# A change to a kernel

A Trainium2 kernel in raw Bass. Each change is traced through the code before it is run; then its result is given, and at the end why.

## The inputs

From the reference program:

~~~python
D_MODEL = 1024
BATCH = 1
SEQ = 256
DEPTH = 1
MLA_HEADS = 4
QK_NOPE = 128
QK_ROPE = 64
V_HEAD = 128
Q_LORA = 256
KV_LORA = 256
QK_HEAD = QK_NOPE + QK_ROPE
MLA_WIDTH = MLA_HEADS * V_HEAD
HG_HEADS = 4
HG_DK = 128
HG_DV = 128
HG_FDIM = HG_HEADS * HG_DK
HG_WIDTH = HG_HEADS * HG_DV
CHUNK = 64
D_MIX = MLA_WIDTH + HG_WIDTH
D_FF = -(-8 * D_MODEL // (3 * 256)) * 256
PLE_DIM = 256
ROPE_THETA = 10000.0
EPS = 1e-6
Q_BLOCK = 128
IN_SIZES = (Q_LORA, KV_LORA, QK_ROPE, HG_FDIM, HG_FDIM, HG_FDIM, HG_WIDTH, HG_WIDTH)
D_IN = sum(IN_SIZES)
IN_SPLITS = tuple(int(v) for v in np.cumsum(IN_SIZES)[:-1])
HEAD_DIM = 64
MOBA_HEADS = 8
FOX_HEADS = 8
A_WIDTH = MOBA_HEADS * HEAD_DIM
B_WIDTH = FOX_HEADS * HEAD_DIM
ROPE_DIM = HEAD_DIM // 4
ROPE_THETA_2 = 500000.0
MOBA_BLOCK = 256
MOBA_TOPK = 3
MOBA_Q_CHUNK = 64
FORGET_BIAS_CENTER = 3.0
PEER_HEADS = 8
PEER_NKEYS = 128
PEER_NEXPERTS = PEER_NKEYS * PEER_NKEYS
PEER_KEY_DIM = 256
PEER_HALF = PEER_KEY_DIM // 2
def setup_inputs(seed=0):
    out = dict(first_inputs(seed))
    for name, value in second_inputs(seed + 1).items():
        if name != "x":
            out[name + "_2"] = value
    return out
def setup_inputs(seed=0):
    import zlib
    import numpy as np
    out = dict(_drawn_inputs(seed))
    spreads = {}
    factors = {'g_qa': 5.759,
     'g_kva': 4.327,
     'g_qn': 5.474,
     'g_kn': 6.151,
     'lb_param': 5.772,
     'g_ple': 3.817,
     'norm_mix_g_2': 4.812,
     'norm_ffn_g_2': 14.702,
     'norm_final_g_2': 8.003}
    for name, (base, spread) in spreads.items():
        noise = np.random.default_rng([zlib.crc32(name.encode()), seed]).standard_normal(out[name].shape)
        drawn = base * np.exp(spread * noise) if base else spread * noise
        out[name] = __import__('jax').numpy.asarray(drawn.astype(out[name].dtype))
    for name, factor in factors.items():
        out[name] = (out[name] * factor).astype(out[name].dtype)
    return out
~~~

## The kernel

This version passes the check below. Parts that the changes do not touch are left out, as marked.

~~~python
from contextlib import ExitStack
import numpy as np
import concourse.bass as bass
from concourse import mybir
DT = mybir.dt
F = DT.float32
FR = DT.float32r
U32 = DT.uint32
ALU = mybir.AluOpType
ACT = mybir.ActivationFunctionType
AX = mybir.AxisListType.X
EPS = 1e-6
RAW, SPL = 4, 4
LOOK = 3
LAST = 4
FFT = 22
NE = 128
NP, NB = 47, 5
ORDER = list(range(NE - NP, NE)) + list(range(NE - NP - 1, -1, -1))
# ... lines 20 to 55 left out
        self.sem, self.n = sem, 0
    def up(self, instruction):
        instruction.then_inc(self.sem, 1)
        self.n += 1
        return self.n
# ... lines 61 to 65 left out
def two(a, n):
    return slice(a * n, a * n + a)
def program(nc, I, out):
    with ExitStack() as ctx:
        sems = {}
        def S(name):
            if name not in sems:
                sems[name] = ctx.enter_context(nc.semaphore("s_" + name))
            return sems[name]
        units = plan()
        index = {u: n for n, u in enumerate(units)}
        def nth(*unit):
            return index[unit]
# ... lines 79 to 93 left out
        st = sb("st", [128, 64])
# ... lines 95 to 103 left out
        B = [ctx.enter_context(nc.psum_tensor(f"bank{i}", [128, 512], F)) for i in range(8)]
# ... lines 105 to 251 left out
        h6 = sb("h6", [128, 2, 1024], F, GT0)
        sq6 = sb("sq6", [128, 2, 1024], F, GT0 + 8192)
        M = Area(R0, GT0 + 1024 * (NE - NP))
# ... lines 255 to 259 left out
        eq = sb("eq", [128, 2, 8, 16, 16], F, QH)
        SS = M.p
        ss = M("ss", [128, 2, 16, 128])
        s2 = M("s2", [128, 4, 128])
        sv = M("sv", [128, 2, 16, 16])
        si = M("si", [128, 2, 16, 16], U32)
        sif = M("sif", [128, 2, 16, 16])
        cand = M("cand", [128, 8, 112])
        bst = M("bst", [128, 2, 8, 16])
        pos_ = M("pos_", [128, 2, 8, 16], U32)
        PA = M.p
        pa = M("pa", [128, 4, 8, 16], U32)
        paf = M("paf", [128, 2, 4, 8, 16])
        ij = M("ij", [128, 2, 2, 8, 16])
        sm5 = M("sm5", [128, 16])
        tq = M("tq", [128, 2, 512])
        qs = [(sb(f"qsh{i}", [128, 1024], FR, a), sb(f"qsl{i}", [128, 1024], FR, b))
              for i, (a, b) in enumerate(((SS, SS + 4096), (SS + 8192, SS + 12288), (QH + 8192, QH + 12288),
                                          (QH + 4096, PA)))]
        Q0 = nth("T", "w_peer_q_2", 0, 512, 0)
        def parts_of(u):
            return qs[u - Q0] if Q0 <= u < Q0 + 4 else (wh[u % SPL], wl[u % SPL])
        def freed_by(u):
            if Q0 <= u < Q0 + 4:
                return Q0 - 8
            return u - (8 if Q0 + 4 <= u < Q0 + 8 else SPL) + 1
        def turned_at(t, i):
            if t == 4:
                return (0, 2, 1, 3)[i], (0, 2, 1, 3)[i]
            return (i if t in (1, 5) else 4 + i), i
        def tile(m):
            return 1 - m // 4, m % 2, m % 4 // 2, 128 * (m % 4 // 2 + 1)
        def parts_until(m):
            return 6 * (m // 4) + (0, 1, 2, 4)[m % 4]
        def built(n):
            return 4 * min(max(0, n - NP - 1), 64)
        def of_expert(n):
# ... lines 297 to 302 stand in the diff
            def fetch(dst, src, name):
                e.dma_start(dst, src).then_inc(S("in_" + name), 16)
            def weights(n):
                for u in range(loaded[0], n):
                    if u >= RAW:
                        e.wait_ge(S("lo"), u - RAW + 1)
                    e.dma_start(raw[u % RAW][:, :], I["wts"][u]).then_inc(S(f"raw{u % RAW}"), 16)
                loaded[0] = n
            loaded = [0]
            xi = I["x"].rearrange("a (q p) d -> p (a q) d", q=2)
            def fetch_x(q):
                for n in range(2):
                    c = two(512, n)
                    fetch(x[:, q, c], xi[:, q, c], f"x{q}{n}")
            fetch(grow[:, :], I["g_mix"], "g0")
            fetch_x(0)
            weights(2)
            fetch_x(1)
            weights(RAW)
            fetch(posi[:, :], I["positions"], "small")
            fetch(ifq[:, :], I["invf"], "small")
            fetch(lb[:, :, :], I["lb"], "small")
            fetch(gqa[:, :], I["g_qkva"], "small")
            fetch(gqk[:, :], I["g_qkn"], "small")
            fetch(gqkr[:, :, :], I["g_qkr"], "small")
            fetch(goutb[:, :], I["g_hgo"], "small")
            weights(nth("D", "w_o", 6))
            e.wait_ge(S("PT_ps"), 4)
            e.wait_ge(S("pv"), 2)
            fetch(gb2[:, :], I["g_ffn"], "ffn")
            fetch(ptok[:, :, :], I["p"].rearrange("a b (q p) d -> p (a b q) d", q=2), "ffn")
            weights(nth("E", "w_gate", 512))
            e.wait_ge(S("done"), nth("D", "w_o", 7) + 1)
            fetch(gpc[:, :], I["g_ple"], "later")
            fetch(gb4[:, :], I["norm_mix_g_2"], "later")
            fetch(wf[:, :, :], I["w_f"], "later")
            fetch(bf[:, :], I["b_forget_2"], "later")
            fetch(cs2[:, :, :, :], I["cs2"], "later")
            weights(nth("D", "w_out_2", 3))
            for w in range(2):
                e.wait_ge(S(f"b_lo{w}"), 2)
            fetch(gb5[:, :], I["norm_ffn_g_2"], "peer")
            fetch(sk[:, :, :], I["sk"], "peer")
            weights(nth("E", "w_peer_q_2", 1024))
            e.wait_ge(S("x"), 16)
            fetch(I["spill"], x[:, :, :], "spill")
            weights(nth("D", "peer_expert_v_2", ORDER[20]))
            e.wait_ge(S("G_ps"), 64)
            e.wait_ge(S("in_spill"), 16)
            fetch(x[:, :, :], I["spill"], "end")
# ... lines 353 to 368 stand in the diff
            def signal(instruction, name):
                ended[name] = ended.get(name, 0) + 1
                prev[0] = name
                instruction.then_inc(S(name), 1)
            def one_by_one():
                if prev[0]:
                    e.wait_ge(S(prev[0]), ended[prev[0]])
            def fill(o, v, name="pool"):
                one_by_one()
                signal(e.memset(o, v), name)
            def keep(o, op, v, pattern, mult, name="pool", base=0):
                one_by_one()
                signal(e.affine_select(out=o, in_=o, compare_op=op, fill=v, base=base, pattern=pattern,
                                       channel_multiplier=mult), name)
            def root(o, ms, made, n, name):
                e.wait_ge(S(made), n)
                one_by_one()
                signal(e.tensor_tensor(o, ms, mhalf[:, 0:o.free_size()], ALU.pow), name)
            def product(o, a, b, name, op=ALU.mult):
                one_by_one()
                signal(e.tensor_tensor(o, a, b, op), name)
            def norm(t):
                for q in range(2):
                    root(st[:, 4 + q:5 + q], st[:, 2 + q:3 + q], "ms", 2 * t + q + 1, "rs")
            fill(mhalf[:, :], -0.5)
            fill(ident[:, :], 0.0)
            keep(ident[:, :], ALU.not_equal, 1.0, [[-1, 128]], 1, "const")
            fill(qTr[:, :, :], 0.0)
            fill(kdz[:, :, :, :, :], 0.0)
            norm(0)
            fill(msk[:, :], 1.0)
            fill(msk[:, 0:1025:64], 0.0, "const")
            fill(MF[:, :, :], 1.0)
            keep(MF[:, 0, :], ALU.is_ge, 0.0, [[1, 128]], -1)
            keep(MF[:, 1, :], ALU.is_ge, 0.0, [[-1, 128]], 1)
            fill(MF[0:64, 0, 64:128], 0.0)
            fill(MF[64:128, 1, 0:64], 0.0, "const")
            fill(qz[:, :, :, :], 0.0, "const")
            root(st[:, 12:16], st[:, 40:44], "ms_1", 1, "rs_1")
# ... lines 408 to 410 left out
            for i in (1, 0):
                root(st[:, 32 + 8 * i:40 + 8 * i], st[:, 48 + 8 * i:56 + 8 * i], "ms_1", 3 - i, "rs_1")
# ... lines 413 to 442 left out
        def vector(e):
# ... lines 444 to 457 left out
            def mean(o, s, squares, n, count, made):
                e.wait_ge(S(squares), n)
                e.tensor_scalar(o, s, 1.0 / count, EPS, ALU.mult, ALU.add).then_inc(S(made), 1)
            def norm_mean(t, q):
                mean(st[:, 2 + q:3 + q], st[:, q:q + 1], "sq", 2 * t + q + 1, 1024, "ms")
            def half_sums(t, q):
                e.wait_ge(S("sq"), 2 * t + q + 1)
                e.tensor_scalar(st[:, 2 + q:3 + q], st[:, q:q + 1], st[:, 6 + q:7 + q], EPS, ALU.add,
                                ALU.add).then_inc(S("ms"), 1)
            def norm_scale(t, q, o, g):
# ... lines 468 to 470 left out
                for n in range(2):
# ... lines 472 to 474 left out
                    e.scalar_tensor_tensor(out=o[:, q, c], in0=x[:, q, c], scalar=st[:, 4 + q:5 + q],
                                           in1=g[:, c] if t else B[2 + n][:, :], op0=ALU.mult,
                                           op1=ALU.mult).then_inc(S("h"), 1)
            def turn_low(t, i):
                q, j = i // 2, i % 2
                o = (slice(None), slice(4 * j, 4 * j + 4), slice(128 * q, 128 * q + 128))
# ... lines 481 to 485 left out
            half_sums(0, 0)
# ... lines 487 to 491 left out
            half_sums(0, 1)
# ... lines 493 to 506 left out
            n = own.up(e.tensor_scalar(an2[:, :, 1, :], ang[:, :, 0, :], 0.15915494309189535, 0.25, ALU.mult, ALU.add))
            for v in (12582912.0, -12582912.0):
                e.wait_ge(own.sem, n)
                n = own.up(e.tensor_scalar(an2[:, :, :, :], an2[:, :, :, :], v, None, ALU.add))
            for c in (6.28125, 0.0019350051879882812, 3.019916050561733e-07):
                e.wait_ge(own.sem, n)
                n = own.up(e.scalar_tensor_tensor(out=ang[:, :, :, :], in0=an2[:, :, :, :], scalar=-c,
                                                  in1=ang[:, :, :, :], op0=ALU.mult, op1=ALU.add))
            e.wait_ge(own.sem, n)
            n = own.up(e.tensor_scalar(ang[:, :, 1, :], ang[:, :, 1, :], 1.5707963267948966, None, ALU.add))
# ... lines 517 to 527 left out
            n = own.up(e.tensor_tensor(lb1[:, :, :], lb[:, 0:2, :], lb[:, 2:4, :], ALU.add))
# ... lines 529 to 533 left out
            n_lb = own.up(e.tensor_scalar(lb2[:, :, :], lb1[:, :, :], -1.0, 1.0, ALU.mult, ALU.add))
# ... lines 535 to 540 left out
            mean(st[:, 40:44], st[:, 6:10], "sq_1", 4, 256, "ms_1")
# ... lines 542 to 544 left out
            for n in (0, 2, 1, 3):
                c = cq[:, n // 2, two(256, n % 2)]
                e.scalar_tensor_tensor(out=c, in0=c, scalar=st[:, 12 + n:13 + n], in1=gqa[:, two(256, n % 2)],
                                       op0=ALU.mult, op1=ALU.mult).then_inc(S("scaled"), 1)
            low(8)
            def gate(n):
# ... lines 551 to 555 left out
                e.tensor_scalar(f, f, lb2[:, d, i:i + 1], lb1[:, d, i:i + 1], ALU.mult, ALU.add).then_inc(S("f"), 1)
                e.wait_ge(S("f"), n + 1)
                e.tensor_scalar(kk[:, d, i, :], f, -1.0, 1.0, ALU.mult, ALU.add).then_inc(S("k"), 1)
# ... lines 559 to 576 left out
            def scan(d):
                b = sg[:, d, :, :].rearrange("p h t -> p (h t)")
                e.wait_ge(S("lf"), d + 1)
                if d == 0:
                    e.wait_ge(S("const"), 2)
                    e.tensor_tensor_scan(b, msk[:, 0:1024], b, 0.0, ALU.mult, ALU.add).then_inc(S("b"), 1)
                else:
                    e.tensor_tensor_scan(b[:, ::-1], msk[:, 1:1025][:, ::-1], b[:, ::-1], 0.0, ALU.mult,
                                         ALU.add).then_inc(S("b"), 1)
# ... lines 586 to 610 left out
            def states(d, i):
# ... lines 612 to 618 left out
                for c in steps:
# ... lines 620 to 624 left out
                    t = e.scalar_tensor_tensor(out=St[:, i, c + step, :], in0=St[:, i, c, :],
                                               scalar=dls[d][:, 4 * i + c:4 * i + c + 1], in1=p,
                                               op0=ALU.mult, op1=ALU.add)
# ... lines 628 to 639 left out
            def turned_by_angle(i, x1, x2, o, a, b, spread, made=None):
                for z, op in enumerate((ALU.subtract, ALU.add)):
# ... lines 642 to 660 left out
            def headed(i):
                s, o = st[:, 16 + 8 * i:24 + 8 * i], st[:, 48 + 8 * i:56 + 8 * i]
                if i:
                    mean(o, s, "sq_1", 12, 192, "ms_1")
                else:
                    e.wait_ge(S("sq_1"), 20)
                    e.tensor_scalar(o, s, 1.0, EPS * 192, ALU.mult, ALU.add).then_inc(S("ms_1"), 1)
            def keys_scaled(n):
# ... lines 669 to 671 left out
                e.tensor_tensor(k8, k8, bc(st[:, 40:48], 2, 128), ALU.mult).then_inc(S("scaled"), 1)
                e.tensor_tensor(kr4[:, :, :, :], bc(rk[:, :, :], 2, 4),
                                bc(st[:, 40:48].rearrange("p (q h) -> p q h", q=2), 3, 64), ALU.mult).then_inc(S("rope"), 1)
# ... lines 675 to 683 left out
            def top_score(n):
# ... lines 685 to 690 left out
                e.scalar_tensor_tensor(out=nm[:, q, 2 * hp:2 * hp + 2], in0=mx[:, q, 2 * hp:2 * hp + 2], scalar=-1.0,
                                       in1=st[:, 32 + n * 2:34 + n * 2], op0=ALU.mult, op1=ALU.mult).then_inc(S("nm"), 1)
# ... lines 693 to 704 left out
            def mixed_low(i, q):
                c = slice(128 * q, 128 * q + 128)
# ... lines 707 to 790 left out
            def out_mean(q):
                mean(dls[1][:, two(4, q)], st[:, 48 + 4 * q:52 + 4 * q], "sq_1", 24 + 4 * q, 128, "ms_1")
# ... lines 793 to 807 left out
            def add_x(last, after, q, base=0):
# ... lines 809 to 812 left out
                for n in range(2):
                    xs = x[:, q, two(512, n)]
                    e.tensor_tensor(xs, B[base + 2 * q + n][:, :], xs, ALU.add).then_inc(S("x"), 1)
# ... lines 816 to 836 left out
            for f in range(FFT):
# ... lines 838 to 840 left out
                if f < FFT - 1:
                    for i, s in enumerate((g, lo2[:, 1, :])):
                        e.wait_ge(S("lows"), 2 * f + i + 1)
                        e.tensor_tensor(s, B[b + i][:, 0:256], lo2[:, i, :], ALU.add).then_inc(S("sums"), 1)
# ... lines 845 to 878 left out
            def gated_in(q):
                for n in range(2):
# ... lines 881 to 885 left out
                    e.tensor_tensor(h2[:, q, c], h2[:, q, c], ppg[:, q, c], ALU.add).then_inc(S("h"), 1)
# ... lines 887 to 895 left out
            for q in range(2):
                for n in range(2):
# ... lines 898 to 900 left out
                    e.tensor_tensor(x[:, q, c], x[:, q, c], sgt[:, q, c], ALU.add).then_inc(S("x"), 1)
# ... lines 902 to 908 left out
            for q in range(2):
                e.wait_ge(S("rs"), 7 + q)
                e.tensor_scalar(dg[:, q, :], ident[:, :], st[:, 4 + q:5 + q], None, ALU.mult).then_inc(S("dg"), 1)
# ... lines 912 to 936 left out
            e.tensor_scalar(fl[:, :], fl[:, :], bf[:, 0:1], None, ALU.add).then_inc(S("f_dve"), 1)
# ... lines 938 to 941 left out
            e.tensor_scalar(f2[:, :], f2[:, :], 1.0, None, ALU.add).then_inc(S("f_dve"), 1)
# ... lines 943 to 947 left out
            n = own.up(e.scalar_tensor_tensor(out=fl[:, :], in0=f2[:, :], scalar=8.0, in1=fl[:, :], op0=ALU.mult,
                                              op1=ALU.add))
            e.wait_ge(S("const"), 6)
            e.wait_ge(own.sem, n)
            e.tensor_tensor_scan(cc[:, :], one8[0:72, :], fl[:, :], 0.0, ALU.mult, ALU.add).then_inc(S("f_dve"), 1)
# ... lines 953 to 956 left out
            def masked(m):
# ... lines 958 to 960 left out
                for p in range(q + 1):
                    e.wait_ge(S("score"), parts_until(m) + p + 1)
                    n = 2 if q else 4
                    e.tensor_tensor(scs[m % 4][:, n * p:n * p + n, 0:K],
                                    B[4 + (p if q else g)][:, :].rearrange("p (n k) -> p n k", n=n),
                                    bc(cmk[:, 256 - K:256], 1, n), ALU.add).then_inc(S("masked"), 1)
# ... lines 967 to 986 left out
            def branch_low(w, q):
                o = (slice(None), slice(4 * w, 4 * w + 4), slice(128 * q, 128 * q + 128))
# ... lines 989 to 991 left out
            def rotary(i, q):
# ... lines 993 to 1007 left out
                e.tensor_tensor(x2, rd2[:, :, :], re2[:, :, :], ALU.add).then_inc(S("rot"), 1)
            def gate_out(i):
# ... lines 1010 to 1012 left out
                for q in range(2):
                    e.tensor_scalar(dst[:, q, n0:n0 + 512], B[2 * (i % 2) + q][:, :], st[:, 4 + q:5 + q], None,
# ... lines 1015 to 1093 left out
            def merge(n):
                e.wait_ge(S("done"), nth("T", "w_branch_a_2", 512 * n, 512, 1) + 1)
                c = two(512, n)
                for q in range(2):
# ... lines 1098 to 1100 left out
                    e.tensor_tensor(sga[:, q, c], sga[:, q, c], sgb[:, q, c], ALU.add).then_inc(S("merged"), 1)
# ... lines 1102 to 1117 left out
            half_sums(4, 0)
# ... lines 1119 to 1123 left out
            half_sums(4, 1)
# ... lines 1125 to 1129 left out
            def sixteen(stage, jobs):
                n = own.n
                for i, (s, tmp, v, k) in enumerate(jobs):
# ... lines 1133 to 1136 left out
                    elif stage == 1:
                        own.up(e.max_index(k[:, 0:8], v[:, 0:8], s))
                    elif stage == 2:
                        own.up(e.match_replace(tmp, v[:, 0:8], s, -3.0e38))
                    elif stage == 3:
# ... lines 1142 to 1158 left out
            def pairs(q):
# ... lines 1160 to 1162 left out
                own.up(e.tensor_tensor(cand[:, :, 0:64].rearrange("p h (a b) -> p h a b", b=16),
                                       bc(v[:, :, 0, 0:4], 3, 16), bc(v[:, :, 1, :], 2, 4), ALU.add))
                n = own.up(e.tensor_tensor(cand[:, :, 64:112].rearrange("p h (a b) -> p h a b", b=4),
                                           bc(v[:, :, 0, 4:16], 3, 4), bc(v[:, :, 1, 0:4], 2, 12), ALU.add))
# ... lines 1167 to 1170 left out
            def ranks(q):
                p_, f = pos_[:, q, :, :], paf[:, q, :, :, :]
                e.wait_ge(own.sem, own.n)
                for k, (v, op) in enumerate(((4, ALU.logical_shift_right), (2, ALU.logical_shift_right),
# ... lines 1175 to 1179 left out
                n = own.up(e.tensor_scalar(f[:, 1, :, :], f[:, 1, :, :], -12.0, None, ALU.add))
# ... lines 1181 to 1189 left out
                n = own.up(e.tensor_tensor(f[:, 1, :, :], f[:, 2, :, :], f[:, 3, :, :], ALU.add))
                e.wait_ge(own.sem, n)
            def at_rank(q, a):
# ... lines 1193 to 1203 left out
                t = e.tensor_reduce(ij[:, a, q, :, :], eq[:, a, :, :, :], AX, ALU.add)
# ... lines 1205 to 1214 left out
            def gain_sum(q):
                b3, c8 = bst[:, q, :, :], sm5[:, 8 * q:8 * q + 8]
                e.wait_ge(S("ss"), 8 + q + 1)
                n = own.up(e.tensor_reduce(c8, b3, AX, ALU.add))
# ... lines 1219 to 1244 left out
            def one_hots(c):
# ... lines 1246 to 1252 left out
                if c % 2 == 0:
                    for k in range(4):
                        a = slice(4 * c + k, 4 * c + k + 1)
# ... lines 1256 to 1261 left out
                    e.tensor_tensor(g[:, 0:c], g[:, 0:c], ga[n % 4][:, 0:c], ALU.mult).then_inc(S("gated_2"), 1)
            def summed(n):
                u = us[n % 2][:, :]
                e.wait_ge(S("u_out"), n - NP)
                e.tensor_tensor(u, B[2 + n % 4][:, 0:256], u, ALU.add).then_inc(S("u_sum"), 1)
            low(nth("U", ORDER[NP]) + 2)
            for c in range(NB - 1):
                one_hots(c)
            for c in range(64):
                n = NP + 1 + c
                summed(n)
                low(nth("U", ORDER[n]) + 2)
                if c + NB - 1 < 64:
                    one_hots(c + NB - 1)
                gated(n)
                v = B[(0, 1, 6, 7)[c % 4]][:, :].rearrange("p (t i) -> p i t", t=4)
                g = gates[:, NE - 1 - n:NE, two(4, c)]
                e.wait_ge(S("gelu"), n + 1)
                e.wait_ge(S("G_out"), c + 1)
                e.tensor_tensor(g, v[:, NE - 1 - n:NE, :], g, ALU.mult).then_inc(S("G"), 1)
            def low_of(n):
                e.wait_ge(S("ah"), FFT + n + 1)
                a, b = of_expert(n)
                e.tensor_tensor(b, gates[:, ORDER[n], :], a.bitcast(F), ALU.subtract).then_inc(S("al"), 1)
            for n in range(NP + 65, NE - 2):
                summed(n)
                low(nth("U", ORDER[n]) + 2)
                gated(n)
                if n in (NE - 6, NE - 5):
                    low_of(n - NE + 6)
            for n in range(NE):
                low(nth("D", "peer_expert_v_2", ORDER[n]) + LOOK)
                if n + 2 < NE:
                    low_of(n + 2)
                if n in (1, 2):
                    summed(NE - 3 + n)
                    gated(NE - 3 + n)
# ... lines 1299 to 1308 stand in the diff
            half_sums(5, 0)
            add_end(0)
            norm_scale(5, 0, h6, gb6)
# ... lines 1312 to 1321 stand in the diff
                for u in range(highs[0], min(n + 1, len(units))):
                    e.wait_ge(S(f"raw{u % RAW}"), 16 * (u // RAW + 1))
                    if u >= SPL:
                        e.wait_ge(S("done"), freed_by(u))
                    if units[u][1] == "w_ple_gate":
                        k = units[u][2]
                        if k == 0:
                            e.wait_ge(S("in_later"), 80)
                        e.activation(wh[u % SPL][:, :], raw[u % RAW][:, :], ACT.Copy,
                                     scale=gpc[:, k:k + 1]).then_inc(S("hi"), 1)
                        continue
                    e.activation(parts_of(u)[0][:, :], raw[u % RAW][:, :], ACT.Copy).then_inc(S("hi"), 1)
                highs[0] = max(highs[0], n + 1)
            highs = [0]
            def copy(o, i):
                return e.activation(o, i, ACT.Copy)
            def half_squares(t, q, o):
                for n in range(2):
                    if t == 0:
                        e.wait_ge(S(f"in_x{q}{n}"), 16)
                    else:
                        e.wait_ge(S("x"), (12 if t == 4 else 16) + 2 * q + n + 1)
                    c = two(512, n)
                    a = e.activation(o[:, q, c], x[:, q, c], ACT.Square, scale=0.03125,
                                     accum_out=st[:, 6 * n + q:6 * n + q + 1])
                a.then_inc(S("sq"), 1)
            def norm_square(t, q, o):
                e.wait_ge(S("x"), (0, 2, 6, 10, 14, 18)[t] + 2 * q)
                e.activation(o[:, q, :], x[:, q, :], ACT.Square, accum_out=st[:, q:q + 1]).then_inc(S("sq"), 1)
            def turn_high(t, i):
                q, j = i // 2, i % 2
                b, n = turned_at(t, i)
                e.wait_ge(S("hT_ps"), 4 * t + n + 1)
                copy(hTh[:, 4 * j:4 * j + 4, 128 * q:128 * q + 128],
                     B[b][:, :].rearrange("p (k t) -> p k t", k=4)).then_inc(S("hT_hi"), 1)
            half_squares(0, 0, h)
            high(0)
# ... lines 1359 to 1361 left out
            half_squares(0, 1, h)
# ... lines 1363 to 1372 left out
            for n in (0, 1, 2, 3):
                e.wait_ge(S("cq"), n // 2 + 1)
                e.activation(sql[:, n, :], cq[:, n // 2, two(256, n % 2)], ACT.Square,
                             accum_out=st[:, 6 + n:7 + n]).then_inc(S("sq_1"), 1)
# ... lines 1377 to 1393 left out
            def head_squares(a, i):
# ... lines 1395 to 1402 left out
                for k in range(8):
                    e.activation(sqm[:, k, :], a8[:, k, :], ACT.Square,
                                 accum_out=st[:, 16 + 8 * i + k:17 + 8 * i + k]).then_inc(S("sq_1"), 1)
# ... lines 1406 to 1408 left out
            def nope_out(i, q):
                e.wait_ge(S("nope_ps"), 2 * i + q + 1)
                e.wait_ge(S("in_small"), 112)
                e.activation((qTn, kTn)[i][:, :, 128 * q:128 * q + 128],
                             B[(2, 6)[q] if i else 0][:, :].rearrange("p (h t) -> p h t", h=4), ACT.Copy,
                             scale=gqk[:, i:i + 1]).then_inc(S("nope"), 1)
            def rope_out(q):
                c = slice(128 * q, 128 * q + 128)
# ... lines 1417 to 1432 left out
            def from_middle(d):
# ... lines 1434 to 1437 left out
                e.activation(e2[:, :], t1[:, :], ACT.Exp, scale=-1.0).then_inc(S("e12"), 1)
            def to_end(d):
# ... lines 1440 to 1442 left out
                e.activation(e3[:, :], t1[:, :], ACT.Exp, scale=-1.0).then_inc(S("e4"), 1)
            def probs(n):
                q, hp = n // 2, n % 2
                e.wait_ge(S("nm"), n + 1)
                for a in range(2):
                    i = 2 * hp + a
                    t = e.activation(P[:, q, i, :], B[6 + hp][:, 256 * a:256 * a + 256], ACT.Exp,
                                     scale=st[:, 32 + 4 * q + i:33 + 4 * q + i],
                                     bias=nm[:, q, i:i + 1], accum_out=sm[:, q, i:i + 1])
# ... lines 1452 to 1455 left out
            def k_decayed_out(d, q):
# ... lines 1457 to 1459 left out
                elif q == 0:
# ... lines 1461 to 1550 left out
            for n in range(8):
                if n % 4 == 0:
                    e.wait_ge(S("o"), 3 + n // 4)
                e.activation(t1[:, two(128, n)], B[4 + n // 4][:, two(128, n % 4)], ACT.Square,
                             accum_out=st[:, 48 + n:49 + n]).then_inc(S("sq_1"), 1)
# ... lines 1556 to 1617 left out
            def gates_out(q):
# ... lines 1619 to 1623 left out
                for n in range(2):
                    e.activation(sgt[:, q, two(512, n)], B[2 * q + n][:, :], ACT.Sigmoid,
                                 scale=st[:, 4 + q:5 + q]).then_inc(S("ple_sig"), 1)
# ... lines 1627 to 1643 left out
            def t_out(n0, dst, made, b):
                e.wait_ge(S("done"), nth("T", "w_in_2", n0, 512, 3) + 1)
                e.wait_ge(S("rs"), 8)
                for q in range(2):
                    e.activation(dst[:, q, :], B[b + q][:, :], ACT.Copy, scale=st[:, 4 + q:5 + q]).then_inc(S(made), 1)
# ... lines 1649 to 1655 left out
            e.activation(f2[:, :], f2[:, :], ACT.Exp, scale=-1.0).then_inc(S("f_act"), 1)
# ... lines 1657 to 1662 left out
            def probs2(m):
                K = tile(m)[3]
                e.wait_ge(S("top"), m + 1)
                for n in range(4):
                    s, c = scs[m % 4][:, n, 0:K], 4 * m + n
                    t = e.activation(s, s, ACT.Exp, scale=0.125, bias=nm2[:, c:c + 1], accum_out=sm2[:, c:c + 1])
# ... lines 1669 to 1676 left out
            def rotary_out(i, q):
                v = B[6][:, :].rearrange("p (r t) -> p r t", r=4)
                c = slice(128 * q, 128 * q + 128)
# ... lines 1680 to 1763 left out
            half_squares(4, 0, h5)
# ... lines 1765 to 1767 left out
            half_squares(4, 1, h5)
# ... lines 1769 to 1785 left out
            for n in range(4, 16):
# ... lines 1787 to 1789 left out
                elif n in (5, 8, 12):
# ... lines 1791 to 1825 left out
            def one_hots(c):
# ... lines 1827 to 1831 left out
                for k in range(4):
                    t = 4 * c + k
                    i = own.up(e.activation(oi[m][:, k, :], iota[:, :], ACT.Abs, scale=-1.0, bias=iT[:, t:t + 1]))
                for k in range(4):
                    t = 4 * c + k
                    e.wait_ge(own.sem, i - 3 + k)
                    e.activation(oi[m][:, k, :], oi[m][:, k, :], ACT.Relu, scale=-2.0,
                                 bias=gT[:, t:t + 1]).then_inc(S("oi_act"), 1)
            for c in range(NB - 1):
                one_hots(c)
            gelu(NP)
            for c in range(64):
                n = NP + 1 + c
                block_out(n)
                if c + NB - 1 < 64:
                    one_hots(c + NB - 1)
                gelu(n)
                v = B[(0, 1, 6, 7)[c % 4]][:, :].rearrange("p (t i) -> p i t", t=4)
                e.wait_ge(S("G_ps"), c + 1)
                copy(gates[:, 0:NE - 1 - n, two(4, c)], v[:, 0:NE - 1 - n, :]).then_inc(S("G_out"), 1)
            def high_of(n):
                if n == 0:
                    e.wait_ge(S("G"), 64)
                elif n >= NP + 2:
                    e.wait_ge(S("gated_2"), n - NP - 1)
                if 2 <= n < 10:
                    e.wait_ge(S("done"), nth("U", ORDER[NE - 1]) + 1)
                elif n >= 10:
                    e.wait_ge(S("done"), nth("D", "peer_expert_v_2", ORDER[n - 8]) + 1)
                copy(of_expert(n)[0], gates[:, ORDER[n], :]).then_inc(S("ah"), 1)
            for n in range(NP + 65, NE - 2):
                block_out(n)
                gelu(n)
                if n in (NE - 6, NE - 5):
                    high_of(n - NE + 6)
            for n in range(NE):
                high(nth("D", "peer_expert_v_2", ORDER[n]) + LOOK)
                if n + 2 < NE:
                    high_of(n + 2)
                if n in (1, 2):
# ... lines 1872 to 1881 stand in the diff
            def begin(unit):
                n = nth(*unit)
                assert n == started[0], (unit, units[started[0]])
                started[0] += 1
                e.wait_ge(S("lo"), n + 1)
                return parts_of(n)
            started = [0]
            def unit_E(unit, o, turned=None):
                wh_, wl_ = begin(unit)
                for k in range(8):
                    c = two(128, k)
                    if turned is not None and k in (0, 4):
                        e.wait_ge(S("hT_lo"), 4 * turned + 3 + k // 4)
                    mm(o, wh_[:, c], hTh[:, k, :], k == 0, False)
                    mm(o, wh_[:, c], hTl[:, k, :], False, False)
                    t = mm(o, wl_[:, c], hTh[:, k, :], False, k == 7)
                t.then_inc(S("done"), 1)
            def unit_M(unit, bank, turned=None):
                wh_, wl_ = begin(unit)
                for k in range(8):
                    c = two(128, k)
                    if turned is not None and k in (0, 4):
                        e.wait_ge(S("hT_lo"), 4 * turned + 3 + k // 4)
                    if k == 7:
                        mm(bank[:, 0:256], wl_[:, c], hTh[:, k, :], False, False)
                    t = mm(bank[:, :], wh_[:, c], hTb[:, :, k, :], k == 0, k == 7)
                    if k < 7:
                        mm(bank[:, 0:256], wl_[:, c], hTh[:, k, :], False, False)
                t.then_inc(S("done"), 1)
            def part_T(held, bank, xh, xl, k0, width, q, first, last):
                for k in range(2):
                    c, s = slice(512 * k, 512 * k + width), two(128, q)
                    mm(bank[:, 0:width], xh[:, k0 + k, s], held[0][:, c], first and k == 0, False)
                    mm(bank[:, 0:width], xh[:, k0 + k, s], held[1][:, c], False, False)
                    t = mm(bank[:, 0:width], xl[:, k0 + k, s], held[0][:, c], False, last and k == 1)
                return t
            def unit_T(unit, banks, xh, xl, k0, width, first, last, turned=None):
                held = begin(unit)
                for q in range(2):
                    if turned is not None:
                        e.wait_ge(S("hT_lo"), 4 * turned + 2 * q + 1 + k0 // 4)
                    t = part_T(held, banks[q], xh, xl, k0, width, q, first, last)
                t.then_inc(S("done"), 1)
            def unit_K(unit, o):
                wh_, wl_ = begin(unit)
                for k in range(8):
                    c = two(64, k)
                    mm(o, wh_[:, c], hTh[:, k, :], k == 0, False)
                    mm(o, wh_[:, c], hTl[:, k, :], False, False)
                    t = mm(o, wl_[:, c], hTh[:, k, :], False, k == 7)
                t.then_inc(S("done"), 1)
            def part_D(held, xh, xl, base, q, first, last):
                s = two(128, q)
                for a, b, f, z in ((xh, held[0], first, False), (xh, held[1], False, False), (xl, held[0], False, last)):
                    for n in range(2):
                        t = mm(B[base + 2 * q + n][:, :], a[:, s], b[:, two(512, n)], f, z)
                return t
            def unit_D(unit, xh, xl, base, first, last, half=False):
                held = begin(unit)
                for q in range(2):
                    t = part_D(held, xh, xl, base, q, first, last)
# ... lines 1943 to 1961 left out
            for n in range(2):
                mm(B[2 + n][:, :], one1[:, :], grow[:, two(512, n)], True, True).then_inc(S("g_ps"), 1)
# ... lines 1964 to 1976 left out
            def gate(n):
# ... lines 1978 to 1980 left out
                elif n in (4, 5):
# ... lines 1982 to 2000 left out
            def heads_turned(a, i, q):
# ... lines 2002 to 2008 left out
                elif q == 1:
# ... lines 2010 to 2019 left out
            def score(n):
# ... lines 2021 to 2026 left out
                for a in range(2):
                    i = 2 * hp + a
                    o = B[6 + hp][:, two(256, a)]
                    mm(o, qTn[:, i, two(128, q)], kTn[:, i, :], True, False)
                    p = mm(o, qTr[:, i, two(128, q)], kTr[:, hp, :], False, True)
# ... lines 2032 to 2041 left out
            def attend(q):
                e.wait_ge(S("PT0"), q + 1)
                e.wait_ge(S("PT1"), q + 1)
                for i in range(4):
                    for kc in range(2):
                        p = mm(B[6][:, two(128, i)], PT[:, q, kc, i, :], va[:, kc, i, :], kc == 0, kc == 1)
                p.then_inc(S("pv"), 1)
            def inner(d, q):
# ... lines 2050 to 2053 left out
                elif d == 1:
                    e.wait_ge(S("St"), 4)
                for i in range(4):
                    c = slice(256 * i + 128 * q, 256 * i + 128 * q + 128)
                    p = mm(B[3][:, two(128, i)], e2[:, c], e1[:, c], True, True)
                p.then_inc(S("A_ps"), 1)
            def k_turned(d, q):
# ... lines 2061 to 2063 left out
                elif q == 1:
                    e.wait_ge(S("At"), 2)
                four(B[2 + 4 * d + q], lambda k: e3[:, 256 * k + 128 * q:256 * k + 128 * q + 128], "kd_ps")
            def states(d, i):
# ... lines 2068 to 2073 left out
                for c in (0, 1, 2) if d == 0 else (3, 2, 1):
                    p = mm(B[2 + 4 * d + i % 2][:, two(128, c)], kdz[:, c // 2, c % 2, i, :], vt[:, c // 2, two(128, i)],
                           True, True)
                p.then_inc(S("S_ps"), 1)
            def output(d, q):
# ... lines 2079 to 2081 left out
                for i in range(4):
                    o = B[4 + q][:, two(128, i)]
                    last = d == 1 and i == 3
                    mm(o, At[:, q, i, :], vt[:, q, two(128, i)], d == 0 and i == 0, False)
                    for par in range(2):
                        ch = 2 * q + par
                        if ch != (0 if d == 0 else 3):
                            p = mm(o, qz[:, par, i, two(128, q)], St[:, i, ch, :], False, last and
# ... lines 2090 to 2107 left out
            def by_halves(name, ks, lh, ll, first, last, at, base=0):
                held = []
                for q in range(2):
                    at(q, -1)
                    s = two(128, q)
                    for i, k in enumerate(ks):
                        if q == 0:
                            held.append(begin(("D", name, k)))
                        wh_, wl_ = held[i]
                        f, z = first and i == 0, last and i == len(ks) - 1
                        for a, b, f_, z_ in ((lh, wh_, f, False), (lh, wl_, False, False), (ll, wh_, False, z)):
                            for n in range(2):
                                t = mm(B[base + 2 * q + n][:, :], a(k)[:, s], b[:, two(512, n)], f_, z_)
                        if q:
                            t.then_inc(S("done"), 1)
                        elif last and i == len(ks) - 1:
# ... lines 2124 to 2192 left out
            for k in range(4):
# ... lines 2194 to 2198 left out
                elif k == 3:
# ... lines 2200 to 2211 left out
            def output_ready(q, i):
                if i == -1:
                    e.wait_ge(S("t_lo"), 5 + q)
                elif q == 0 and i == 1:
                    mixed(1, 1)
                elif q == 0 and i == 3:
# ... lines 2218 to 2251 left out
            def down_ready(q, i):
                if q == 0 and i < 2:
                    e.wait_ge(S("al"), FFT - 1 + i)
                elif q == 1 and i == 1:
# ... lines 2256 to 2258 left out
            def gate_ready(q, i):
                if i == -1:
                    e.wait_ge(S("hT_lo"), 9 + 2 * q)
                elif q == 0 and i == 1:
# ... lines 2263 to 2266 left out
            def embedded(q, i):
# ... lines 2268 to 2270 left out
                elif q == 1 and i == 2:
# ... lines 2272 to 2275 left out
            for q in range(2):
                e.wait_ge(S("ple_sig"), 2 * q + 2)
                for k in range(3):
# ... lines 2279 to 2285 left out
                    elif k:
# ... lines 2287 to 2289 left out
            for n in range(4):
                unit_E(("E", "w_in_2", 2048 + 128 * n), B[(4, 5, 2, 3)[n]][:, 0:256])
                if n == 1:
                    e.wait_ge(S("dg"), 2)
                    e.wait_ge(S("const"), 6)
                    for q in range(2):
                        p = mm(B[6][:, two(128, q)], one8[:, 0:128], dg[:, q, :], True, True)
                    p.then_inc(S("rb_ps"), 1)
                if n == 1:
                    e.wait_ge(S("f_dve"), 1)
                    o = B[7][0:72, 0:256]
                    for k in range(8):
                        mm(o, wfh[:, k, :], hTh[:, k, :], k == 0, False)
                        mm(o, wfl[:, k, :], hTh[:, k, :], False, False)
                        p = mm(o, wfh[:, k, :], hTl[:, k, :], False, k == 7)
                    p.then_inc(S("f_ps"), 1)
            def score2(m):
# ... lines 2307 to 2312 left out
                elif m == 1:
                    e.wait_ge(S("kqb"), 8)
                elif m == 4:
# ... lines 2316 to 2318 left out
                elif m >= 4:
                    e.wait_ge(S("masked"), 6)
                for hp in range(2):
                    b, c = (B[4 + hp], 0) if q else (B[4 + g], 256 * hp)
                    for a in range(2):
                        o = b[:, c + K * a:c + K * a + K]
                        n = 2 * g + hp
                        p = mm(o, qz_[:, n, a, two(128, q)], kTb[:, a, n, 0:K] if w else kTa[:, n, 0:K], True, True)
# ... lines 2327 to 2332 left out
            def attend2(m):
# ... lines 2334 to 2344 left out
                for n in range(4):
                    i = 4 * g + n
                    for kc in range(q + 1):
                        p = mm(B[7][:, two(64, i)], PT2[m % 4][:, n, kc, :], v[:, kc, two(64, i)], kc == 0, kc == q)
# ... lines 2349 to 2462 left out
            def summed(q, i):
                if i == -1 and q == 0:
                    e.wait_ge(S("hT_lo"), 20)
                elif q == 1 and i == 2:
                    turn_x(0)
                elif q == 1 and i == 3:
# ... lines 2469 to 2474 left out
            for q in range(2):
                for k in range(4):
# ... lines 2477 to 2482 left out
                    elif k == 3:
# ... lines 2484 to 2486 left out
                    elif q == 1 and k == 1:
                        queries_turned(0)
            def ranked(i):
# ... lines 2490 to 2492 left out
                for q in range(2):
                    if i:
                        e.wait_ge(S("ss"), 2 * i + q - 1)
                    for m in range(4 * i, 4 * i + 4):
                        p = mm(B[6 + q][:, two(128, m % 4)], qh[:, m, two(128, q)], sk[:, m, :], True, True)
                    p.then_inc(S("ss_ps"), 1)
            for n in range(4, 16):
# ... lines 2500 to 2504 left out
                elif n == 5:
                    ranked(0)
                elif n in (8, 12):
# ... lines 2508 to 2517 left out
            for n in range(1, NP):
                early(n)
            e.wait_ge(S("ss"), 8)
            e.wait_ge(S("best"), 5)
            for q in range(2):
                for a in range(2):
                    e.transpose(B[6][:, 256 * a + 128 * q:256 * a + 128 * q + 128],
                                ij[:, a, q, :, :].rearrange("p h k -> p (h k)"), ident[:, :])
                p = e.transpose(B[7][:, two(128, q)], bst[:, q, :, :].rearrange("p h k -> p (h k)"), ident[:, :])
            p.then_inc(S("ss_ps"), 1)
            early(NP)
            for c in range(64):
                early(NP + 1 + c)
                m, b = c % NB, B[(0, 1, 6, 7)[c % 4]]
                e.wait_ge(S("oj"), c + 1)
                if c % 2:
                    e.wait_ge(S("oi_act"), 2 * c + 2)
                else:
                    e.wait_ge(S("oi"), 2 * c + 4)
                if c >= 4:
                    e.wait_ge(S("G"), c - 3)
                elif c == 2:
                    e.wait_ge(S("ss"), 11)
                for k in range(4):
                    p = mm(b[:, two(128, k)], oj[m][:, k, :], oi[m][:, k, :], True, True)
                p.then_inc(S("G_ps"), 1)
            for n in range(NP + 65, NE):
                early(n)
            for n in range(NE - LAST):
                if n == 0:
                    e.wait_ge(S("G"), 64)
                    e.wait_ge(S("gelu"), NE - 2)
                e.wait_ge(S("al"), FFT + n + 1)
                unit_D(("D", "peer_expert_v_2", ORDER[n]), *of_expert(n), 0, n == 0, False)
            held = []
            for n in range(NE - LAST, NE):
                e.wait_ge(S("al"), FFT + n + 1)
# ... lines 2555 to 2565 stand in the diff
        def _(e):
            sync(e)
        @block.vector
        def _(e):
            vector(e)
        @block.scalar
        def _(e):
            scalar(e)
        @block.gpsimd
        def _(e):
            gpsimd(e)
        @block.tensor
        def _(e):
            tensor(e)
def layout(inputs):
    a = {n: np.asarray(v) for n, v in inputs.items()}
    units = plan()
    w = np.zeros((len(units), 128, 1024), np.float32)
    for n, u in enumerate(units):
        if u[0] == "U":
            e = a["peer_expert_u_2"][0, 128 * u[1]:128 * u[1] + 128]
            w[n] = e.reshape(128, 8, 128).transpose(2, 1, 0).reshape(128, 1024)
            continue
        m = a[u[1]][0]
        if u[0] == "E":
            w[n] = m[:, u[2]:u[2] + 128].reshape(8, 128, 128).transpose(1, 0, 2).reshape(128, 1024)
        elif u[0] == "K":
            w[n, :, 0:512] = m[:, u[2]:u[2] + 64].reshape(8, 128, 64).transpose(1, 0, 2).reshape(128, 512)
        elif u[0] == "T":
            s = m[256 * u[4]:256 * u[4] + 256, u[2]:u[2] + u[3]].reshape(2, 128, u[3]).transpose(1, 0, 2)
            w[n].reshape(128, 2, 512)[:, :, 0:u[3]] = s
        else:
            w[n] = m[128 * u[2]:128 * u[2] + 128]
    rows = lambda v: np.ascontiguousarray(np.broadcast_to(v.reshape(1, -1), (128, v.size)))
    k = {"wts": w, "x": a["x"], "p": a["p"]}
    k["g_mix"] = np.ascontiguousarray(a["g_mix"].reshape(1, 1024))
    for n in ("g_ffn", "g_hgo", "norm_mix_g_2", "norm_ffn_g_2", "norm_final_g_2"):
        k[n] = rows(a[n])
# ... lines 2604 to 2631 left out
~~~

## The check

Each version is built for the chip and then run in the instruction-level simulator with its race detector on. The run must end, and the outputs must be finite and agree with the reference within bounds. A version can fail by a data race, a semaphore race, a deadlock, NaN or inf, wrong values, a read of memory that it has not written, or a refusal by the build. The simulator fills memory that was never written with NaN and refuses most reads of bytes that still belong to an earlier tile.

## Change 1, to the kernel above

~~~diff
--- before.py
+++ after.py
@@ -297,6 +297,11 @@
             if n < 2:
                 return ah[n][:, :], al[n][:, :]
             return hTh[:, (n - 2) % 8, :], hTl[:, (n - 2) % 8, :]
+        ENDS = (slice(0, 512), slice(512, 768), slice(768, 1024))
+        CUT = 448
+        def end_of(c):
+            b, n = divmod(c.start, 512)
+            return B[2 + b][:, n:n + c.stop - c.start]
         hs = (h, h2, h2, h2, h5)
         gains_of = (None, gb2, None, gb4, gb5)
         def sync(e):
@@ -353,16 +358,12 @@
             fetch(gb6[:, :], I["norm_final_g_2"], "end")
             weights(len(units))
             o3 = out.rearrange("a (q p) d -> p (a q) d", q=2)
-            for q in range(2):
-                for n in range(2):
-                    if q == 0:
-                        e.wait_ge(S("h"), 16 + n + 1)
-                    elif n == 0:
-                        e.wait_ge(S("out_act"), 1)
-                    else:
-                        e.wait_ge(S("out_dve"), 1)
-                    fetch(o3[:, q, two(512, n)], h6[:, q, two(512, n)], "out")
-            e.wait_ge(S("in_out"), 64)
+            for n in range(2):
+                e.wait_ge(S("h"), 16 + n + 1)
+                fetch(o3[:, 0, two(512, n)], h6[:, 0, two(512, n)], "out")
+            e.wait_ge(S("out_dve"), 1)
+            fetch(o3[:, 1, CUT:1024], h6[:, 1, CUT:1024], "out")
+            e.wait_ge(S("in_out"), 48)
         def gpsimd(e):
             ended = {}
             prev = [None]
@@ -1299,10 +1300,10 @@
             e.wait_ge(S("in_end"), 32)
             def add_end(n):
                 e.wait_ge(S("half"), 9 + n)
-                c = two(512, n)
-                e.tensor_tensor(x[:, 1, c], B[2 + n][:, :], x[:, 1, c], ALU.add).then_inc(S("x"), 1)
+                c = ENDS[n]
+                e.tensor_tensor(x[:, 1, c], end_of(c), x[:, 1, c], ALU.add).then_inc(S("x"), 1)
             def weighted_end(n):
-                c = two(512, n)
+                c = ENDS[n]
                 e.wait_ge(S("x"), 19 + n)
                 e.tensor_tensor(h6[:, 1, c], x[:, 1, c], gb6[:, c], ALU.mult).then_inc(S("xg"), 1)
             add_x(len(units) - 1, 8, 0)
@@ -1312,10 +1313,16 @@
             weighted_end(0)
             add_end(1)
             weighted_end(1)
-            half_sums(5, 1)
+            e.wait_ge(S("sq"), 13)
+            n = own.up(e.tensor_scalar(st[:, 11:12], st[:, 1:2], st[:, 7:8], EPS, ALU.add, ALU.add))
+            add_end(2)
+            weighted_end(2)
+            e.wait_ge(S("sq"), 14)
+            e.wait_ge(own.sem, n)
+            e.tensor_scalar(st[:, 3:4], st[:, 11:12], st[:, 9:10], None, ALU.add).then_inc(S("ms"), 1)
             e.wait_ge(S("rs"), 12)
-            e.wait_ge(S("xg"), 2)
-            e.tensor_scalar(h6[:, 1, 512:1024], h6[:, 1, 512:1024], st[:, 5:6], None, ALU.mult).then_inc(S("out_dve"), 1)
+            e.wait_ge(S("xg"), 3)
+            e.tensor_scalar(h6[:, 1, CUT:1024], h6[:, 1, CUT:1024], st[:, 5:6], None, ALU.mult).then_inc(S("out_dve"), 1)
         def scalar(e):
             own = Count(S("act"))
             def high(n):
@@ -1872,10 +1879,18 @@
                     block_out(NE - 3 + n)
                     gelu(NE - 3 + n)
             half_squares(5, 0, sq6)
-            half_squares(5, 1, sq6)
+            for n, c in enumerate(ENDS):
+                e.wait_ge(S("x"), 19 + n)
+                k = (1, 7, 9)[n]
+                e.activation(sq6[:, 1, c], x[:, 1, c], ACT.Square, scale=0.03125,
+                             accum_out=st[:, k:k + 1]).then_inc(S("sq"), 1)
             e.wait_ge(S("rs"), 12)
             e.wait_ge(S("xg"), 1)
-            e.activation(h6[:, 1, 0:512], h6[:, 1, 0:512], ACT.Copy, scale=st[:, 5:6]).then_inc(S("out_act"), 1)
+            e.activation(h6[:, 1, 0:CUT], h6[:, 1, 0:CUT], ACT.Copy, scale=st[:, 5:6]).then_inc(S("out_act"), 1)
+            e.wait_ge(S("out_act"), 1)
+            e.dma_start(out.rearrange("a (q p) d -> p (a q) d", q=2)[:, 1, 0:CUT], h6[:, 1, 0:CUT]).then_inc(
+                S("out_half"), 16)
+            e.wait_ge(S("out_half"), 16)
         def tensor(e):
             def mm(o, l, r, first, last):
                 return e.matmul(o, l, r, start=first, stop=last, skip_group_check=True)
@@ -2555,11 +2570,11 @@
                 held.append(begin(("D", "peer_expert_v_2", ORDER[n])))
                 t = part_D(held[-1], *of_expert(n), 0, 0, False, n == NE - 1)
             t.then_inc(S("half"), 1)
-            for i in range(2):
+            for c in ENDS:
                 for n in range(NE - LAST, NE):
                     (xh, xl), (wh_, wl_) = of_expert(n), held[n - NE + LAST]
                     for a, b in ((xh, wh_), (xh, wl_), (xl, wh_)):
-                        t = mm(B[2 + i][:, :], a[:, 128:256], b[:, two(512, i)], False, False)
+                        t = mm(end_of(c), a[:, 128:256], b[:, c], False, False)
                 t.then_inc(S("half"), 1)
         block = ctx.enter_context(nc.Block())
         @block.sync
~~~

### Trace

1. The hunks, in order.
- Helpers: `ENDS` = 0:512, 512:768, 768:1024; `CUT = 448`; `end_of(c)` maps a column range to `B[2]` or `B[3]`.
- Sync: three output DMAs instead of four, `in_out` target 48, the `out_act` wait removed.
- Vector `add_end` and `weighted_end`: ranges taken from `ENDS`; semaphores `half`, `x`, `xg`.
- Vector tail: `half_sums(5, 1)` replaced by two sums through `st[:, 11:12]`; waits `sq` 13 and 14, `xg` 3; scale over 448:1024.
- Scalar tail: three squares into `st` columns 1, 7, 9; copy over 0:448; its own DMA on new semaphore `out_half`.
- Tensor tail: three matmul groups instead of two, each raising `half`.

2. `end_of` by hand. `divmod(0, 512)` = (0, 0) gives `B[2][:, 0:512]`. `divmod(512, 512)` = (1, 0) gives `B[3][:, 0:256]`. `divmod(768, 512)` = (1, 256) gives `B[3][:, 256:512]`. Widths 512, 256 and 256 match `b[:, c]` and `x[:, 1, c]`. The layout matches `part_D`, which writes `B[2*q + n]` from `b[:, two(512, n)]`. All new matmuls have `start=False`. The bits were set over the full banks by `unit_D` from n = 0 on, so each group adds onto the right partial sum. The second and third ranges now share one bank.

3. `half` counts. `add_x(len(units) - 1, 8, 0)` and the old `9 + n` put the q = 0 increment at 8. The new groups raise 9 (`B[2]`), 10 (`B[3][:, 0:256]`) and 11 (`B[3][:, 256:512]`). `add_end(0)`, `add_end(1)` and `add_end(2)` wait for 9, 10 and 11. Each read follows the completion of the group that writes its own columns. All increments come from TensorE matmuls, which finish in program order per the Trainium skill, TensorE: Matmul & The Clock Gate.

4. Does anything keep VectorE's read of `B[3]` apart from TensorE's later writes to `B[3]`? `add_end(1)` waits only `half >= 10`, then reads `B[3][:, 0:256]` on all 128 partitions. The tensor loop `for c in ENDS:` holds no wait. After the increment to 10, TensorE goes straight into the third group: 4 experts × 3 = 12 matmuls into `B[3][:, 256:512]`, with 128 output partitions from `a[:, 128:256]`. TensorE never waits for `x` 20, and VectorE does not wait for `half` 11 before this read. Neither side is ordered after the other.

In the old code group i wrote `B[2 + i]` and `add_end(0)` read `B[2]` while TensorE wrote `B[3]`, a different bank. `add_end(1)` read `B[3]` only after the last matmul. The split removes that separation.

The Trainium skill, PSUM — Partial Sum Buffer, states that a TensorE write and a VectorE read on one bank and quadrant collide even at disjoint columns, and that guarding goes by bank, not by address. Here all four quadrants of bank 3 are shared. This is an unordered PSUM bank conflict.

5. `x` counts. `norm_square` constants and `16 + 2*q + n + 1` give 17 and 18 for `add_x` at q = 0, then 19, 20 and 21 for the three `add_end` calls. `weighted_end(n)` waits `19 + n` before reading `x[:, 1, c]`, which closes the same-engine read after write. The scalar loop waits the same values for the same ranges. Both engines only read `x` there.

6. `sq` counts. `half_sums(5, 0)` waits `2*5 + 0 + 1` = 11, raised by `half_squares(5, 0, sq6)`. The new squares raise 12, 13 and 14. The wait for 13 covers columns 1 and 7, and the wait for 14 covers column 9. One engine raises `sq` and the Scalar queue is FIFO, so each count has one meaning.

Is there a cycle? The wait for 13 needs `x` 20, issued earlier by `add_end(1)`. The wait for 14 needs `x` 21, from `add_end(2)` before it. `rs` 12 needs `ms` 12, raised by the new final sum, exactly one increment as before. No cycle forms.

7. Values of the norm. Squares use `scale=0.03125`, so each accumulates sum/1024. `st[:, 11]` = col 1 + col 7 + EPS, then `st[:, 3]` = col 11 + col 9. The three ranges cover 0:1024 once. `root` reads `st[:, 2 + q]` = column 3 and writes column 5, as before. The read of column 11 follows its write through `e.wait_ge(own.sem, n)`. Both pointer scalars are fp32 in SBUF starting at partition 0.

8. New names. Column 9 was last used in the first layer (`st[:, 6 + n:7 + n]`, read by `mean(st[:, 40:44], st[:, 6:10], ...)` on VectorE). The new Scalar write waits `x` 21, raised by a far later Vector instruction, so the old read is behind it. Column 11 is written by the new instruction before its only read. No printed line uses column 11 elsewhere.

9. `h6[:, 1, :]`. Scalar scales 0:448 after `xg >= 1`, which covers 0:512 from `weighted_end(0)`. Vector scales 448:1024 after `xg >= 3`, which covers all three products. The two scaled ranges are disjoint, so every column is scaled once. Both wait `rs >= 12` for `st[:, 5:6]`.

10. Output DMAs. Sync stores q = 0 in two halves after `h` 17 and 18, then 448:1024 of q = 1 after `out_dve`. Three DMAs × 16 = 48, which matches the final wait, and no partial value is waited on. The removed `out_act` wait reappears on Scalar, ahead of its own `dma_start` of 0:448. The Trainium skill, DMA: Bandwidth & Descriptors, lists ACT as a hardware-descriptor queue for plain copies. `out_half` has one DMA and a wait for 16. DRAM ranges are disjoint and cover all 1024 columns. One added semaphore is small growth; the total cannot be formed from the printed lines.

11. Weighing. Counts, values, coverage and operands close in steps 2, 3 and 5 to 10. The open fault is step 4: the read of `B[3][:, 0:256]` in `add_end(1)` against twelve matmuls into `B[3][:, 256:512]`, with no semaphore in either direction on any schedule. The bytes are disjoint, so a detector that worked by address alone would let it through with right values. The check counts a PSUM bank conflict as a data race, so the forecast is failure by that conflict at the end of the run.

Verdict before the run: it fails with a data race (chance of passing: 14 in 100).

### Result

The version failed with a data race.

~~~text
PsumBankConflict: PSUM bank conflict (core 0): DVE READ(bank3) and the earlier PE WRITE(bank3) both use PSUM bank 3, partitions 0-31, and nothing orders them: the earlier instruction is PE instruction #7572 and engine DVE is only synchronized with PE instructions through #7560.
Prior Instruction I-16818 :  PE Matmult out=[dt.float32@bank3_set+256:[[512, 128], [1, 256]]] in=[dt.float32r@wh0_55_set+768:[[1024, 128], [1, 256]], dt.float32r@hTb_50_set+3456:[[4096, 128], [1, 128]]] start_tensor_calc=False stop_tensor_calc=False tile_size=(128, 128) tile_position=(0, 0)  update:S[s_half]++1
Current Instruction I-4499 : DVE TensorTensor wait:S[s_half]>=10 out=[dt.float32@x_49_set+1536:[[2048, 128], [1, 256]]] in=[dt.float32@bank3_set:[[512, 128], [1, 256]], dt.float32@x_49_set+1536:[[2048, 128], [1, 256]]] op=AluOpType.add  update:S[s_x]++1
~~~

## Trying a fix

Step 4 found it: PE #7572, the last matmul of the third group, against `add_end(1)`, whose `S[s_half]>=10` covers PE only through #7560. The third group needs a wait for `x` 20; waiting for `half` 11 in `add_end(1)` would forfeit the early read.

~~~diff
--- before.py
+++ after.py
@@ -2572,4 +2572,6 @@
             t.then_inc(S("half"), 1)
             for c in ENDS:
+                if c.start == 768:
+                    e.wait_ge(S("x"), 20)
                 for n in range(NE - LAST, NE):
                     (xh, xl), (wh_, wl_) = of_expert(n), held[n - NE + LAST]
~~~

`x` reaches 20 when `add_end(1)` completes its read of `B[3]`, so the last twelve matmuls follow that read, and `add_end(2)` follows them through `half` 11. The new edge makes no cycle: `x` 20 needs `half` 10, `rs` 11 and earlier work, none behind the third group. Increment 21 is ordered after the wait. What remains is a fault hidden behind the first, such as a left-out use of `st[:, 11:12]`; that looks unlikely. Chance of passing: 90 in 100.

The patched version passed the check.

The run confirms that the wait for `x` 20 closes the conflict, makes no cycle and uncovers no second fault; the patched version was not run on a chip. The patch cures. It gives up the overlap of the third group with `add_end(1)` and the Vector work queued before it. A separate bank for the third group's matmuls would also keep them apart from that read, but the earlier experts' sums of those columns lie in `B[3]` and would have to be added too. The forecast's `rs` 11 guesses at the left-out lines of `norm_scale`.

## Why change 1 failed

The rule is the one that step 4 takes from the PSUM page: two engines on one bank and quadrant need an order between them even at disjoint columns. Before the change, `add_end(1)` read `B[3]` only after the last matmul. By that page, a chip on which the accesses overlap raises a collision error and mostly hands the reader wrong data (not run).

The trace in hindsight. Step 4 decided it, and it holds. Step 11's doubt about a detector working by address alone is settled: this one reports the conflict by bank although the columns are disjoint. Some steps leaned on left-out lines. Step 3 inferred `half` = 8 for q = 0 from constants, since the waits of `add_x` are not printed. Step 6 took ScalarE as the only source of `sq`. Step 8 took the first layer as the last use of column 9. The trace named no second fault, and the patched version showed none.

To carry over. When a matmul output is cut into pieces narrower than a bank so that evacuation starts earlier, map each piece to its PSUM bank. Check that no piece is read while a later group still writes the same bank and quadrant, even at other columns.
